# A change to a kernel

A Trainium2 kernel in Tile. Each change is traced through the code before it is run; then its result is given, and at the end why.

## The inputs

From the reference program:

~~~python
D_MODEL = 1024
BATCH = 1
SEQ = 1024
DEPTH = 1
HEAD_DIM = 64
W_FOX = (D_MODEL * 3 // 8) // HEAD_DIM * HEAD_DIM
N_HEADS_FOX = W_FOX // HEAD_DIM
CONV_CH = D_MODEL // 4
W_DIL = D_MODEL - W_FOX - CONV_CH
N_HEADS_DIL = W_DIL // HEAD_DIM
DILATION_PAIRS = ((128, 1), (512, 4), (2048, 16))
CONV_K = 31
FFN_CONV_K = 3
D_FF = ((8 * D_MODEL // 3 + 127) // 128) * 128
Q_BLOCK = 128
EPS = 1e-6
OFF_QA = 0
OFF_KA = OFF_QA + W_FOX
OFF_VA = OFF_KA + W_FOX
OFF_FA = OFF_VA + W_FOX
OFF_QB = OFF_FA + N_HEADS_FOX
OFF_KB = OFF_QB + W_DIL
OFF_VB = OFF_KB + W_DIL
OFF_GV = OFF_VB + W_DIL
OFF_GG = OFF_GV + CONV_CH
N_IN = OFF_GG + CONV_CH
kernel_name = 'hybrid_fox_dilated_conformer_convffn'
_first_inputs = setup_inputs
_narrow_inputs = setup_inputs
~~~

The reference program's inputs, by name, type and shape:

~~~text
x: float32 [1, 1024, 1024]
ln1_g: float32 [1, 1024]
w_in: float32 [1, 1024, 2822]
b_forget: float32 [1, 6]
g_out_fox: float32 [1, 384]
g_out_dil: float32 [1, 384]
conv_w: float32 [1, 31, 256]
conv_b: float32 [1, 256]
cnorm_g: float32 [1, 256]
cnorm_b: float32 [1, 256]
w_o: float32 [1, 1024, 1024]
ln2_g: float32 [1, 1024]
w_up: float32 [1, 1024, 5632]
ffn_conv_w: float32 [1, 3, 5632]
ffn_conv_b: float32 [1, 5632]
w_down: float32 [1, 2816, 1024]
g_final: float32 [1024]
~~~

## The kernel

This version passes the check below.

~~~python
from contextlib import ExitStack, nullcontext
import concourse.bass as bass
import concourse.tile as tile
from concourse import mybir
from concourse._compat import with_exitstack
F32 = mybir.dt.float32
F32R = mybir.dt.float32r
BF16 = mybir.dt.bfloat16
AF = mybir.ActivationFunctionType
ALU = mybir.AluOpType
PSUM = bass.MemoryType.PSUM
P = 128
S = 1024
D = 1024
DT = D // P
NT = S // P
HALF = 512
NFOX = 6
NPAIR = 3
DFF = 2816
NFF = DFF // P
EPS = 1e-6
W0, W1, W2, W3 = 1.0, 0.4, 1.4, 2.0
BIG = 1e30
NOUT1 = 8
N2 = 0
FE = (0, 6, 5, 4)
ORD = (1, 6, 7, 5, 4, 2, 3)
PARTS = ((0, 1, 2), (3, 4, 5), (6, 7, 8))
NPR = 9
LAST = 2 * NPR
NL = NFF - LAST
C_LN1, C_LN2, C_GF, C_GFOX, C_GDIL = 0, 8, 16, 24, 27
C_CB, C_CNG, C_CNB, C_CW = 30, 32, 34, 36
C_FW = C_CW + 62
C_FB = C_FW + 3 * 44
C_BF = C_FB + 44
N_PAR = C_BF + NFOX
@with_exitstack
def hybrid_trunk(ctx: ExitStack, tc: tile.TileContext, xT, par, win, wvf, wo, wup, wdn,
                 tri, ident, dtab, outT):
    nc = tc.nc
    V, A, G, T = nc.vector, nc.scalar, nc.gpsimd, nc.tensor
    cp = ctx.enter_context(tc.tile_pool(name="cp", bufs=1))
    wp = ctx.enter_context(tc.tile_pool(name="wp", bufs=4))
    ap_ = ctx.enter_context(tc.tile_pool(name="ap", bufs=16))
    dram = ctx.enter_context(tc.tile_pool(name="dram", bufs=1, space=bass.MemoryType.DRAM))
    A.preload_act_table_set("natural_log_exp_and_others")
    prm = cp.tile([P, N_PAR], F32, name="prm")
    g1c = cp.tile([P, DT], F32, name="g1c")
    A.dma_start(g1c, par[:, C_LN1:C_LN1 + DT])
    A.dma_start(prm, par)
    idf = cp.tile([P, P], F32, name="idf")
    A.dma_start(idf, ident)
    trf = cp.tile([P, P], F32, name="trf")
    A.dma_start(trf, tri)
    idb = cp.tile([P, P], BF16, name="idb")
    mkb = cp.tile([P, P], BF16, name="mkb")
    onf = cp.tile([P, P], F32, name="onf")
    V.memset(onf, 1.0)
    epst = cp.tile([P, 1], F32, name="epst")
    V.memset(epst, EPS)
    def ln_exp_set():
        tc.keep_in_program_order(A.preload_act_table_set("natural_log_exp_and_others"))
    def col(c):
        return prm[:, c:c + 1]
    def act_tile(name, dt=F32R):
        return ap_.tile([P, S], dt, tag="act", name=name, bufs=16)
    def pair_tile(name, shape=None, dt=F32R):
        return ap_.tile(shape or [P, S], dt, tag="pair", name=name, bufs=8)
    def load_w(src, kt, name, hi_eng=None, lo_eng=None):
        with tc.high_priority():
            raw = wp.tile([P, 4, P], F32, tag="raw", name=f"raw_{name}", bufs=2)
            nc.sync.dma_start(raw[:, 0:kt, :], src)
            hi = wp.tile([P, 4, P], F32R, tag="wh", name=f"wh_{name}", bufs=3)
            lo = wp.tile([P, 4, P], F32R, tag="wl", name=f"wl_{name}", bufs=3)
            if hi_eng is G:
                G.tensor_scalar(hi[:, 0:kt], raw[:, 0:kt], 1.0, 0.0, op0=ALU.mult, op1=ALU.add)
            elif hi_eng is V:
                V.tensor_copy(hi[:, 0:kt], raw[:, 0:kt])
            else:
                A.copy(hi[:, 0:kt], raw[:, 0:kt])
            (lo_eng or G).tensor_sub(lo[:, 0:kt], raw[:, 0:kt], hi[:, 0:kt].bitcast(F32))
        return [(hi[:, j, :], lo[:, j, :]) for j in range(kt)]
    def load_chunk(src, kt, name, **kw):
        w = []
        for k0 in range(0, kt, 4):
            n = min(4, kt - k0)
            w += load_w(src[:, k0:k0 + n, :], n, f"{name}_{k0}", **kw)
        return w
    def mm3(ps, w, x, sl, first, last):
        wh, wl = w
        xh, xl = x
        T.matmul(ps, lhsT=wh, rhs=xh[:, sl], start=first, stop=False)
        T.matmul(ps, lhsT=wh, rhs=xl[:, sl], start=False, stop=False)
        T.matmul(ps, lhsT=wl, rhs=xh[:, sl], start=False, stop=last)
    def mm_gen(ps, ws, xs, sl):
        n = len(ws)
        for i in range(n):
            mm3(ps, ws[i], xs[i], sl, i == 0, i == n - 1)
            yield
    def drain(gen):
        for _ in gen:
            pass
    def mm_all(ps, ws, xs, sl):
        drain(mm_gen(ps, ws, xs, sl))
    def colsum(ps, *srcs):
        for n, o in enumerate(srcs):
            T.matmul(ps, lhsT=onf, rhs=o, start=n == 0, stop=n == len(srcs) - 1)
    def rsqrt(out, ps, n_mean, v, t):
        V.tensor_scalar(v, ps, 1.0 / n_mean, EPS, op0=ALU.mult, op1=ALU.add)
        A.activation(t, v, AF.Ln)
        A.activation(out, t, AF.Exp, scale=-0.5)
        V.tensor_mul(t, out, out)
        V.tensor_mul(t, t, v)
        V.tensor_scalar(t, t, -0.5, 1.5, op0=ALU.mult, op1=ALU.add)
        V.tensor_mul(out, out, t)
    HS = [slice(0, HALF), slice(HALF, S)]
    with ExitStack() as cb_:
        bp = cb_.enter_context(tc.tile_pool(name="bp", bufs=1))
        ps1 = cb_.enter_context(tc.tile_pool(name="ps1", bufs=2, space=PSUM))
        def sp_tile(name, shape=None, dt=F32):
            return bp.tile(shape or [P, S], dt, tag="sp", name=name, bufs=4)
        def y_tile(name):
            return bp.tile([P, S], F32, tag="y", name=name, bufs=4)
        def mm_ps(name, n=HALF):
            return ps1.tile([P, HALF], F32, tag="mm", name=name, bufs=2)
        def s_ps(name):
            return ps1.tile([P, HALF], F32, tag="s", name=name, bufs=3)
        def pt_ps(name):
            return ps1.tile([P, HALF], F32, tag="pt", name=name, bufs=2)
        def half_rsqrt(out, ps, n_mean, name):
            v = bp.tile([P, HALF], F32, tag="ph", name=f"{name}v", bufs=2)
            t = bp.tile([P, HALF], F32, tag="pl", name=f"{name}t", bufs=2)
            rsqrt(out, ps, n_mean, v, t)
        w_first = [load_chunk(win[c], 8, f"w{c}", hi_eng=G if c == 12 else None) if False else None
                   for c in ()]
        order = (12, 14, 13, 15)
        xs = []
        acc = bp.tile([P, S], F32, tag="cbA", name="xacc", bufs=1)
        wq = [[], []]
        gps = [[mm_ps("gv0a"), mm_ps("gv0b")], [s_ps("gg0a"), s_ps("gg0b")]]
        sq = None
        for k in range(DT):
            xr = sp_tile(f"xr{k}")
            xh, xl = act_tile(f"xh{k}"), act_tile(f"xl{k}")
            parts = HS if k == 0 else [slice(0, S)]
            for n, sl in enumerate(parts):
                with tc.high_priority():
                    nc.sync.dma_start(xr[:, sl], xT[k][:, sl])
                if k in (0, 4):
                    for c in range(2) if k else (n,):
                        wq[c] += load_w(win[order[c]][:, k:k + 4, :], 4, f"w{order[c]}_{k}", hi_eng=G if k else V)
            for sl in parts:
                A.activation(xh[:, sl], xr[:, sl], AF.Identity, scale=g1c[:, k:k + 1])
                V.scalar_tensor_tensor(xl[:, sl], xr[:, sl], g1c[:, k:k + 1], xh[:, sl].bitcast(F32),
                                       op0=ALU.mult, op1=ALU.subtract)
            xs.append((xh, xl))
            for c in range(2):
                for i in range(2):
                    mm3(gps[c][i], wq[c][k], xs[k], HS[i], k == 0, k == DT - 1)
            if k == 0:
                A.activation(acc, xr, AF.Square)
            else:
                if k % 2 == 1:
                    sq = bp.tile([P, 2, S], F32, tag="VS", name=f"sq{k}", bufs=3)
                A.activation(sq[:, k % 2], xr, AF.Square)
                V.tensor_add(acc, acc, sq[:, k % 2])
        r1b = cp.tile([P, S], F32, tag="rb", name="r1b", bufs=1)
        for i in range(2):
            ps = pt_ps(f"r1ps{i}")
            colsum(ps, acc[:, HS[i]])
            half_rsqrt(r1b[:, HS[i]], ps, D, f"r1{i}")
        V.tensor_copy(idb, idf)
        V.tensor_scalar(mkb, trf, -BIG, BIG, op0=ALU.mult, op1=ALU.add)
        r1c = cp.tile([P, NT], F32, name="r1c")
        rps = pt_ps("r1cps")
        for t in range(NT):
            T.transpose(rps[:, 32 * t:32 * t + 32], r1b[0:32, P * t:P * t + P], idf[0:32, 0:32])
        V.tensor_copy(r1c, rps[:, 0:32 * NT].rearrange("p (t c) -> p t c", c=32)[:, :, 0])
        us = [y_tile(f"gv{c}") for c in range(2)]
        gsg = [y_tile(f"gg{c}") for c in range(2)]
        for i in range(2):
            A.copy(us[0][:, HS[i]], gps[0][i])
            V.tensor_copy(gsg[0][:, HS[i]], gps[1][i])
        V.tensor_mul(us[0], us[0], r1b)
        V.tensor_mul(gsg[0], gsg[0], r1b)
        yc = [bp.tile([P, S], F32, tag=f"yc{c}", name=f"yc{c}") for c in range(2)]
        def gates1():
            for dst, wi in ((us[1], 13), (gsg[1], 15)):
                w = load_chunk(win[wi], 8, f"w{wi}")
                for i in range(2):
                    ps = mm_ps(f"g{wi}_{i}")
                    mm_all(ps, w, xs, HS[i])
                    V.tensor_mul(dst[:, HS[i]], ps, r1b[:, HS[i]])
        def gate_mul(c):
            A.activation(gsg[c], gsg[c], AF.Sigmoid)
            ln_exp_set()
            V.tensor_mul(us[c], us[c], gsg[c])
        wv = []
        for g in range(4):
            raw = sp_tile(f"wvr{g}", [P, 2, 390])
            nc.sync.dma_start(raw, wvf[g])
            hi = pair_tile(f"wvh{g}", [P, 2, 390])
            lo = pair_tile(f"wvl{g}", [P, 2, 390])
            A.copy(hi, raw)
            (G if g % 2 else V).tensor_sub(lo, raw, hi.bitcast(F32))
            wv += [(hi[:, j, :], lo[:, j, :]) for j in range(2)]
        fg = cp.tile([P, NT, NFOX], F32, name="fg")
        VS = [bp.tile([P, NT, 4, 64], F32R, tag="VS", name=f"VS{p}", bufs=3) for p in range(NPAIR)]
        for t in range(NT):
            ps = mm_ps(f"vps{t}")
            sl = slice(P * t, P * t + P)
            for k in range(DT):
                (wh, wl), (xh, xl) = wv[k], xs[k]
                T.matmul(ps[:, 0:390], lhsT=xh[:, sl], rhs=wh, start=k == 0, stop=False)
                T.matmul(ps[:, 0:390], lhsT=xh[:, sl], rhs=wl, start=False, stop=False)
                T.matmul(ps[:, 0:390], lhsT=xl[:, sl], rhs=wh, start=False, stop=k == DT - 1)
            vf = bp.tile([P, 390], F32, tag="ev", name=f"vf{t}", bufs=2)
            A.activation(vf, ps[:, 0:390], AF.Identity, scale=r1c[:, t:t + 1])
            for p in range(NPAIR):
                src = vf[:, P * p:P * p + P].rearrange("p (h d) -> p h d", d=64)
                A.copy(VS[p][:, t, 0::3, :], src)
                G.tensor_sub(VS[p][:, t, 1:3, :], src, VS[p][:, t, 0::3, :].bitcast(F32))
            G.tensor_add(fg[:, t, :], vf[:, 384:390], prm[:, C_BF:C_BF + NFOX])
        def proj_q(pr, out):
            QA, QB = pair_tile(f"QA{pr}"), pair_tile(f"QB{pr}")
            out["Q"] = (QA, QB)
            w = load_chunk(win[pr if pr < 3 else pr + 3], 8, f"wq{pr}")
            for i in range(2):
                ps = mm_ps(f"qps{pr}_{i}")
                yield from mm_gen(ps, w, xs, HS[i])
                qs = bp.tile([P, HALF], F32, tag="ev", name=f"qs{pr}_{i}", bufs=2)
                V.scalar_tensor_tensor(qs, ps, -0.125, r1b[:, HS[i]], op0=ALU.mult, op1=ALU.mult)
                h = HS[i]
                A.copy(QA[0:64, h], qs[0:64])
                A.copy(QB[64:128, h], qs[64:128])
                G.tensor_sub(QA[64:128, h], qs[0:64], QA[0:64, h].bitcast(F32))
                G.tensor_sub(QB[0:64, h], qs[64:128], QB[64:128, h].bitcast(F32))
        def proj_k(pr, out):
            KA = pair_tile(f"KA{pr}")
            if pr in (2, 4):
                kk = bp.tile([P, 2, S], F32R, tag="VS", name=f"KBL{pr}", bufs=3)
                KB, KL = kk[:, 0, :], kk[:, 1, :]
            else:
                KB, KL = pair_tile(f"KB{pr}"), pair_tile(f"KL{pr}")
            out["K"], out["KL"] = (KA, KB), KL
            w = load_chunk(win[pr + 3 if pr < 3 else pr + 6], 8, f"wk{pr}")
            for i in range(2):
                ps = mm_ps(f"kps{pr}_{i}")
                for n, _ in enumerate(mm_gen(ps, w, xs, HS[i])):
                    yield
                    if i == 0 and n == 3:
                        out.pop("late", lambda: None)()
                ks = bp.tile([P, HALF], F32, tag="ev", name=f"ks{pr}_{i}", bufs=2)
                V.tensor_mul(ks, ps, r1b[:, HS[i]])
                h = HS[i]
                A.copy(KA[0:64, h], ks[0:64])
                A.copy(KB[64:128, h], ks[64:128])
                G.tensor_scalar(KA[64:128, h], ks[0:64], 1.0, 0.0, op0=ALU.mult, op1=ALU.add)
                G.tensor_scalar(KB[0:64, h], ks[64:128], 1.0, 0.0, op0=ALU.mult, op1=ALU.add)
                V.tensor_sub(KL[0:64, h], ks[0:64], KA[0:64, h].bitcast(F32))
                V.tensor_sub(KL[64:128, h], ks[64:128], KB[64:128, h].bitcast(F32))
        def proj_v(pr, out):
            VSp = bp.tile([P, NT, 4, 64], F32R, tag="VS", name=f"VS{pr}", bufs=3)
            out["V"] = VSp
            w = load_chunk(win[13 + pr], 8, f"wv{pr}")
            vss = []
            def turn_v(i, vs):
                tp = pt_ps(f"vtp{pr}_{i}")
                for j in range(4):
                    T.transpose(tp[:, P * j:P * j + P], vs[:, P * j:P * j + P], idf)
                src = tp.rearrange("p (t h d) -> p t h d", t=4, d=64)
                hi = VSp[:, 4 * i:4 * i + 4, 0::3, :]
                A.copy(hi, src)
                V.tensor_sub(VSp[:, 4 * i:4 * i + 4, 1:3, :], src, hi.bitcast(F32))
            for i in range(2):
                ps = mm_ps(f"vtps{pr}_{i}")
                yield from mm_gen(ps, w, xs, HS[i])
                vs = bp.tile([P, HALF], F32, tag="ev", name=f"vs{pr}_{i}", bufs=2)
                V.tensor_mul(vs, ps, r1b[:, HS[i]])
                if i == 1:
                    turn_v(0, vss[0])
                vss.append(vs)
            out["late"] = lambda: turn_v(1, vss[1])
        def proj(pr, out):
            yield from proj_q(pr, out)
            if pr >= 3:
                yield from proj_v(pr, out)
            else:
                out["V"] = VS[pr]
            yield from proj_k(pr, out)
        def attention(pr, a, bias, fox, y):
            Q, K, KL, VSp = a["Q"], a["K"], a["KL"], a["V"]
            steps = [(i, h) for i in range(NT // 2) for h in range(2)]
            ws = {}
            def scores(n):
                i, h = steps[n]
                ro = slice(64 * h, 64 * h + 64)
                nm = f"{pr}_{i}_{h}"
                ws[n] = []
                for j in range(2):
                    qi = 2 * i + j
                    nk = P * (qi + 1)
                    qsl = slice(P * qi, nk)
                    w = sp_tile(f"w{nm}_{j}")
                    mn = None
                    for c0 in range(0, nk, HALF):
                        m = min(HALF, nk - c0)
                        ks = slice(c0, c0 + m)
                        ps = s_ps(f"s{nm}_{j}_{c0}")
                        diag = fox and c0 + m == nk
                        T.matmul(ps[:, 0:m], lhsT=Q[h][:, qsl], rhs=K[h][:, ks], start=True, stop=False)
                        T.matmul(ps[:, 0:m], lhsT=Q[h][ro, qsl], rhs=KL[ro, ks], start=False, stop=not diag)
                        if diag:
                            T.matmul(ps[:, m - P:m], lhsT=mkb, rhs=idb, start=False, stop=True)
                        m2 = bp.tile([P, 1], F32, tag="mn", name=f"mn{nm}_{j}_{c0}", bufs=8)
                        b = bias[h][:, ks] if fox else bias[h][:, S - nk + c0:S - nk + c0 + m]
                        V.tensor_tensor_reduce(out=w[:, ks], in0=ps[:, 0:m], in1=b, scale=1.0,
                                               scalar=3.0e38 if mn is None else mn,
                                               op0=ALU.add, op1=ALU.min, accum_out=m2)
                        mn = m2
                    den = bp.tile([P, 1], F32, tag="den", name=f"den{nm}_{j}", bufs=4)
                    A.activation(w[:, 0:nk], w[:, 0:nk], AF.Exp, scale=-1.0, bias=mn, accum_out=den)
                    rd = bp.tile([P, 1], F32, tag="rd", name=f"rd{nm}_{j}", bufs=4)
                    V.reciprocal(rd, den)
                    G.tensor_scalar(w[:, 0:nk], w[:, 0:nk], rd, 1.0, op0=ALU.mult, op1=ALU.mult)
                    ws[n].append(w)
                    yield W0 if n < 2 else W1
            def turn(n, m):
                i, h = steps[n]
                nm = f"{pr}_{i}_{h}_{m}"
                blocks = [(2 * m, 0), (2 * m, 1), (2 * m + 1, 0), (2 * m + 1, 1)]
                if m == i:
                    blocks.pop(2)
                pt = pt_ps(f"pt{nm}")
                for b, (kt, j) in enumerate(blocks):
                    T.transpose(pt[:, P * b:P * b + P], ws[n][j][:, P * kt:P * kt + P], idf)
                w = P * len(blocks)
                ph = bp.tile([P, HALF], F32R, tag="ph", name=f"ph{nm}", bufs=2)
                pl = bp.tile([P, HALF], F32R, tag="pl", name=f"pl{nm}", bufs=2)
                A.copy(ph[:, 0:w], pt[:, 0:w])
                V.tensor_sub(pl[:, 0:w], pt[:, 0:w], ph[:, 0:w].bitcast(F32))
                return ph, pl
            def values(n, m, av, phl):
                i, h = steps[n]
                for kk in range(2):
                    kt = 2 * m + kk
                    vt = VSp[:, kt, 2 * h:2 * h + 2, :].rearrange("p f d -> p (f d)")
                    full = m < i or kk == 0
                    o = av[:, 0:256] if full else av[:, P:256]
                    r = slice(256 * kk, 256 * kk + 256 if full else 384)
                    T.matmul(o, lhsT=vt, rhs=phl[0][:, r], start=kt == 0, stop=False)
                    T.matmul(o, lhsT=vt, rhs=phl[1][:, r], start=False, stop=kt == 2 * i + 1)
            yield from scores(0)
            yield from scores(1)
            for n, (i, h) in enumerate(steps):
                ro = slice(64 * h, 64 * h + 64)
                rx = slice(64 - 64 * h, 128 - 64 * h)
                av = ps1.tile([P, 256], F32, tag="av", name=f"av{pr}_{i}_{h}", bufs=1)
                prev = None
                for m in range(i + 1):
                    cur = turn(n, m)
                    yield W2 if n + 2 < len(steps) else W3
                    if prev is not None:
                        values(n, m - 1, av, prev)
                    prev = cur
                if n + 2 < len(steps):
                    yield from scores(n + 2)
                values(n, i, av, prev)
                tmp = bp.tile([P, 256], F32, tag="yt", name=f"yt{pr}_{i}_{h}", bufs=1)
                A.copy(tmp[ro], av[rx])
                V.tensor_add(y[ro, 256 * i:256 * i + 256], av[ro], tmp[ro])
        def mix(main, fill, units):
            due = 0.0
            for weight in main:
                due += weight * units / (4 * W0 + 12 * W1 + 12 * W2 + 8 * W3)
                while due >= 1:
                    due -= 1
                    next(fill, None)
        at = {pr: {} for pr in range(6)}
        def small(name):
            return cp.tile([P, NT * NFOX], F32, name=name)
        fgv = fg.rearrange("p t h -> p (t h)")
        ab, z, t2, pl_ = small("lf_a"), small("lf_z"), small("lf_t"), small("lf_p")
        V.tensor_scalar(ab, fgv, -1.0, None, op0=ALU.mult)
        V.tensor_tensor(ab, ab, fgv, op=ALU.min)
        A.activation(z, ab, AF.Exp)
        V.tensor_scalar(t2, z, 2.0, None, op0=ALU.add)
        V.reciprocal(t2, t2)
        V.tensor_mul(z, z, t2)
        V.tensor_mul(t2, z, z)
        V.tensor_scalar(pl_, t2, 1.0 / 17, None, op0=ALU.mult)
        for n in (15, 13, 11, 9, 7, 5, 3):
            V.scalar_tensor_tensor(pl_, pl_, 1.0 / n, t2, op0=ALU.add, op1=ALU.mult)
        V.scalar_tensor_tensor(pl_, pl_, 1.0, z, op0=ALU.add, op1=ALU.mult)
        V.tensor_scalar(ab, fgv, 0.0, None, op0=ALU.min)
        V.scalar_tensor_tensor(ab, pl_, -2.0, ab, op0=ALU.mult, op1=ALU.add)
        def decay_sums():
            nn = NT * NFOX
            cps = pt_ps("cps")
            T.matmul(cps[:, 0:nn], lhsT=trf, rhs=ab, start=True, stop=False)
            for t in range(NT - 1):
                n = NT - 1 - t
                T.matmul(cps[:, NFOX * (t + 1):nn].rearrange("p (t h) -> p t h", h=NFOX), lhsT=onf,
                         rhs=ab[:, NFOX * t:NFOX * t + NFOX].rearrange("p (o h) -> p o h", o=1)
                         .broadcast_to([P, n, NFOX]), start=False, stop=t == NT - 2)
            csum = small("lf_c")
            V.tensor_copy(csum, cps[:, 0:nn])
            ctp = pt_ps("ctp")
            T.transpose(ctp[0:nn, 0:P], csum, idf)
            ct = cp.tile([nn, P], F32, name="ct")
            V.tensor_copy(ct, ctp[0:nn, 0:P])
            cd = dram.tile([NT, NFOX, P], F32, name="cd")
            nc.sync.dma_start(cd.rearrange("t h s -> (t h) s"), ct)
            return cd
        def decay(h):
            t = cp.tile([P, S], F32, tag="rb2", name=f"cb{h}", bufs=1) if h % 2 else \
                bp.tile([P, S], F32, tag="cbA", name=f"cb{h}", bufs=1)
            src = st["cd"][:, h, :].rearrange("(o t) s -> o t s", o=1)
            nc.sync.dma_start(t.rearrange("p (t s) -> p t s", s=P), src.broadcast_to([P, NT, P]))
            return t
        def conv_taps(c):
            wc, u, y = C_CW + 31 * c, us[c], yc[c]
            V.tensor_scalar(y, u, col(wc + 30), col(C_CB + c), op0=ALU.mult, op1=ALU.add)
            for d in range(1, 31):
                V.scalar_tensor_tensor(y[:, d:], u[:, 0:S - d], col(wc + 30 - d), y[:, d:],
                                       op0=ALU.mult, op1=ALU.add)
        def conv_norm(i):
            if True:
                ps = pt_ps(f"cmu{i}")
                colsum(ps, yc[0][:, HS[i]], yc[1][:, HS[i]])
                for c in range(2):
                    V.scalar_tensor_tensor(yc[c][:, HS[i]], ps, -1.0 / 256, yc[c][:, HS[i]],
                                           op0=ALU.mult, op1=ALU.add)
                q = [bp.tile([P, HALF], F32, tag="ph" if c else "pl", name=f"cq{i}{c}", bufs=2)
                     for c in range(2)]
                for c in range(2):
                    A.activation(q[c], yc[c][:, HS[i]], AF.Square)
                ps = pt_ps(f"cvar{i}")
                colsum(ps, *q)
                rb = bp.tile([P, HALF], F32, tag="ev", name=f"crb{i}", bufs=2)
                half_rsqrt(rb, ps, 256, f"cr{i}")
                for c in range(2):
                    G.tensor_mul(yc[c][:, HS[i]], yc[c][:, HS[i]], rb)
            for c in range(2) if i else ():
                A.activation(yc[c], yc[c], AF.Silu, scale=col(C_CNG + c), bias=col(C_CNB + c))
            if i:
                ln_exp_set()
        def group_norm(ys, i, name, eng):
            q = [bp.tile([P, HALF], F32, tag=("pl", "ph")[c % 2], name=f"{name}q{i}{c}", bufs=2)
                 for c in range(3)]
            for c in range(3):
                A.activation(q[c], ys[c][:, HS[i]], AF.Square)
            for c in range(1, 3):
                eng.tensor_add(q[0], q[0], q[c])
            ps = pt_ps(f"{name}ps{i}")
            colsum(ps, q[0])
            rb = bp.tile([P, HALF], F32, tag="ev", name=f"{name}r{i}", bufs=2)
            half_rsqrt(rb, ps, 384, f"{name}{i}")
            for c in range(3):
                eng.tensor_mul(ys[c][:, HS[i]], ys[c][:, HS[i]], rb)
        dil_tab = None
        yf, yd = [], []
        yhl = [None] * DT
        def split(dst, src, g=None, parts=(slice(0, S),)):
            if yhl[dst] is None:
                yhl[dst] = act_tile(f"yh{dst}"), act_tile(f"yl{dst}")
            h, l = yhl[dst]
            for sl in parts:
                if g is None:
                    A.copy(h[:, sl], src[:, sl])
                    G.tensor_sub(l[:, sl], src[:, sl], h[:, sl].bitcast(F32))
                else:
                    A.activation(h[:, sl], src[:, sl], AF.Identity, scale=col(g))
                    V.scalar_tensor_tensor(l[:, sl], src[:, sl], col(g), h[:, sl].bitcast(F32),
                                           op0=ALU.mult, op1=ALU.subtract)
        x1 = []
        def x1_tile(e):
            x1.append(pair_tile(f"x1_{e}", dt=F32))
            nc.sync.dma_start(x1[e], xT[e])
        CF = (6, 7, 0, 1, 2)
        def out1(e):
            x1_tile(e)
            w = load_chunk(wo[e][:, 6:8], 2, f"woc_{e}") + load_chunk(wo[e][:, 0:3], 3, f"wof_{e}")
            for i in range(2):
                ps = mm_ps(f"oc_{e}_{i}")
                yield from mm_gen(ps, w, [yhl[k] for k in CF], HS[i])
                V.tensor_add(x1[e][:, HS[i]], ps, x1[e][:, HS[i]])
        gate_mul(0)
        gates1()
        gate_mul(1)
        st = {}
        def fill1():
            yield from proj_q(2, at[2])
            conv_norm(0)
            at[2]["V"] = VS[2]
            yield from proj_k(2, at[2])
            conv_norm(1)
        def fill3():
            yield from proj_q(4, at[4])
            group_norm(yf, 0, "rf", G)
            yield from proj_v(4, at[4])
            group_norm(yf, 1, "rf", G)
            yield from proj_k(4, at[4])
        def last_fill():
            for e in range(3):
                yield from out1(e)
        drain(proj_q(0, at[0]))
        st["cd"] = decay_sums()
        at[0]["V"] = VS[0]
        drain(proj_k(0, at[0]))
        for pr in range(6):
            fox = pr < 3
            y = cp.tile([P, S], F32, tag="rb2", name="y4", bufs=1) if pr == 4 else y_tile(f"y{pr}")
            (yf if fox else yd).append(y)
            if fox:
                bias = [decay(2 * pr), decay(2 * pr + 1)]
            elif pr == 3:
                dil_tab = bp.tile([P, S], F32, tag="cbA", name="dil_tab", bufs=1)
                nc.sync.dma_start(dil_tab, dtab)
                bias = [dil_tab, dil_tab]
            if pr == 1:
                fill = fill1()
            elif pr == 3:
                fill = fill3()
            elif pr < 5:
                fill = proj(pr + 1, at[pr + 1])
            else:
                fill = last_fill()
            mix(attention(pr, at[pr], bias, fox, y), fill, (32, 32, 48, 48, 48, 30)[pr])
            drain(fill)
            if pr == 0:
                for c in range(2):
                    conv_taps(c)
            if pr == 4:
                for c in range(2):
                    split(6 + c, yc[c])
                for c in range(3):
                    split(c, yf[c], C_GFOX + c)
        for i in range(2):
            group_norm(yd, i, "rd", V)
            for c in range(3):
                split(3 + c, yd[c], C_GDIL + c, [HS[i]])
        for e in range(3, NOUT1):
            drain(out1(e))
        for e in range(NOUT1, DT):
            x1_tile(e)
    fp = ctx.enter_context(tc.tile_pool(name="fp", bufs=1, reuse_waits="tile"))
    ps2 = ctx.enter_context(tc.tile_pool(name="ps2", bufs=8, space=PSUM, reuse_waits="tile"))
    def bank(name):
        return ps2.tile([P, HALF], F32, tag="up", name=name, bufs=8)
    def cb_tile(name, shape=None, dt=F32):
        return fp.tile(shape or [P, 2, HALF], dt, tag="cb", name=name, bufs=12)
    def hid_tile(tag, name, shape=None, dt=F32R):
        return fp.tile(shape or [P, S], dt, tag="x", name=name, bufs=4)
    def ur_tile(name, shape=None):
        return fp.tile(shape or [P, S], F32, tag="ur", name=name, bufs=2)
    ring = []
    START = "RwwwwRw"
    def raw_tile(name, shape=None):
        ring.append(START[len(ring)] if len(ring) < len(START) else ring[-7])
        if ring[-1] == "R":
            return wp.tile(shape or [P, 4, P], F32, tag="raw", name=name, bufs=2)
        return fp.tile(shape or [P, 4, P], F32, tag="rw2", name=name, bufs=5)
    def load_res(src, kt, name):
        with tc.high_priority():
            raw = fp.tile([P, 4, P], F32, tag="rw2", name=f"raw_{name}", bufs=5)[:, 0:kt]
            nc.sync.dma_start(raw, src)
            t = cb_tile(f"res_{name}", [P, 2, 4, P], F32R)
            hi, lo = t[:, 0, 0:kt], t[:, 1, 0:kt]
            A.copy(hi, raw)
            G.tensor_sub(lo, raw, hi.bitcast(F32))
        return [(hi[:, j, :], lo[:, j, :]) for j in range(kt)]
    tb = [hid_tile("x", f"tb{k}", [P, 2, HALF], F32) for k in range(4)]
    acc2 = ur_tile("acc2")
    sq2 = ur_tile("sq2", [P, 2, HALF])
    r2b = cp.tile([P, S], F32, tag="rb", name="r2b", bufs=1)
    r2vt = cp.tile([P, 2, HALF], F32, tag="rb2", name="r2vt", bufs=1)
    comb = {}
    def half_pair(name, pool, dt=F32):
        if pool == "a":
            return ap_.tile([P, 2, HALF], dt, tag="act", name=name, bufs=16)
        return cb_tile(name, None, dt)
    def comb_tile(b, k, pool):
        comb[b, k] = half_pair(f"{b}_{k}", pool, F32R)
    def comb_split(b, k, src, eng):
        t = comb[b, k]
        A.copy(t[:, 0, :], src)
        eng.tensor_sub(t[:, 1, :], src, t[:, 0, :].bitcast(F32))
    def wsum(j, src=None, n=4):
        if src is None:
            src = {11: wup[j][:, 0:4], 12: wup[j][:, 4:8],
                   21: wup[NFF + j][:, 0:4], 22: wup[NFF + j][:, 4:8]}
        def tile_(name):
            return raw_tile(f"{name}_{j}")[:, 0:n]
        def block(b):
            t = tile_(f"a{b}")
            nc.sync.dma_start(t, src[b])
            return t
        with tc.high_priority() if j not in (0, 1) else nullcontext():
            a11, a21, a22 = block(11), block(21), block(22)
            s1 = tile_("s1")
            V.tensor_add(s1, a21, a22)
            s2 = tile_("s2")
            V.tensor_sub(s2, s1, a11)
            V.tensor_sub(a21, a11, a21)
            a12 = block(12)
            s4 = tile_("s4")
            V.tensor_sub(s4, a12, s2)
        return {1: a11, 2: a12, 3: s4, 4: a22, 5: s1, 6: s2, 7: a21}
    wod = {}
    def out2(e, i):
        ps = bank(f"o2_{e}_{i}")
        if i == 0 and e < 2:
            w = load_chunk(wo[e][:, 3:6], 3, f"od{e}")
        else:
            if e not in wod:
                wod[e] = load_res(wo[e][:, 3:6], 3, f"od{e}")
            w = wod[e]
        mm_all(ps, w, yhl[3:6], HS[i])
        x_ = x1[e][:, HS[i]]
        V.tensor_add(x_, ps, x_)
        q = sq2[:, e % 2, :] if e else acc2[:, HS[i]]
        A.activation(q, x_, AF.Square)
        if 0 < e < DT - 1:
            (V if e > 4 else G).tensor_add(acc2[:, HS[i]], acc2[:, HS[i]], q)
    def norm2(i):
        ps = bank(f"r2ps{i}")
        colsum(ps, acc2[:, HS[i]], sq2[:, 1, :])
        with tc.high_priority():
            rsqrt(r2b[:, HS[i]], ps, D, r2vt[:, 0, :], r2vt[:, 1, :])
    for e in range(DT):
        out2(e, 0)
    ws0 = wsum(0)
    r1w = load_res(wup[1][:, 0:4], 4, "u1a"), load_res(wup[1][:, 4:8], 4, "u1b")
    for b in ("b11", "b21"):
        for k in range(4):
            comb_tile(b, k, "a")
    g1 = [half_pair(f"g1_{k}", "aacc"[k]) for k in range(4)]
    for e in range(DT):
        out2(e, 1)
        if e == N2:
            norm2(0)
        A.activation(g1[e % 4][:, e // 4, :], x1[e][:, HS[1]], AF.Identity, scale=col(C_LN2 + e))
    for r, b in enumerate(("b11", "b21")):
        for k in range(4):
            V.scalar_tensor_tensor(tb[k][:, r, :], x1[4 * r + k][:, HS[0]], col(C_LN2 + 4 * r + k),
                                   r2b[:, HS[0]], op0=ALU.mult, op1=ALU.mult)
            comb_split(b, k, tb[k][:, r, :], G if k % 2 else V)
    PROD = {1: "b11", 2: "b21", 3: "b22", 4: "t4", 5: "t1", 6: "t2", 7: "t3"}
    FULL = slice(0, HALF)
    def wsplit(j, n, t, nk=4):
        with tc.high_priority():
            hi = wp.tile([P, 4, P], F32R, tag="wh", name=f"wh{j}_{n}", bufs=3)[:, 0:nk]
            lo = wp.tile([P, 4, P], F32R, tag="wl", name=f"wl{j}_{n}", bufs=3)[:, 0:nk]
            A.copy(hi, t)
            G.tensor_sub(lo, t, hi.bitcast(F32))
        return [(hi[:, k, :], lo[:, k, :]) for k in range(nk)]
    def prod(ps, n, w, late=False, x=None):
        x = x or [comb[PROD[n], k] for k in range(4)]
        x = [(t[:, 0, :], t[:, 1, :]) for t in x]
        if late:
            for k in range(4):
                T.matmul(ps, lhsT=w[k][0], rhs=x[k][0], start=k == 0, stop=False)
                T.matmul(ps, lhsT=w[k][1], rhs=x[k][0], start=False, stop=False)
            for k in range(4):
                T.matmul(ps, lhsT=w[k][0], rhs=x[k][1], start=False, stop=k == 3)
            return
        for k in range(len(w)):
            mm3(ps, w[k], x[k], FULL, k == 0, k == len(w) - 1)
    def early(j, ws, w, then=lambda: None):
        X, X2 = bank(f"x{j}"), bank(f"xx{j}")
        prod(X, 1, w[0])
        then()
        prod(X2, 2, w[1])
        return dict(m={1: X, 2: X2}, ws=ws)
    pre = {0: early(0, ws0, [wsplit(0, n, ws0[n]) for n in (1, 2)], lambda: norm2(1)),
           1: early(1, None, r1w)}
    b11, b21 = [[tb[k][:, r, :] for k in range(4)] for r in range(2)]
    b12, b22 = [[g1[k][:, r, :] for k in range(4)] for r in range(2)]
    g2 = [half_pair(f"g2_{k}", "a") for k in range(4)]
    t3, t2 = [[g2[k][:, r, :] for k in range(4)] for r in range(2)]
    r2h = r2b[:, HS[1]]
    COMB = (("t3", "aacc"), ("t2", "cccc"), ("b22", "cccc"), ("t1", "aaaa"), ("t4", "aacc"))
    for b, pools in COMB:
        for k in range(4):
            comb_tile(b, k, pools[k])
    for k in range(4):
        (G if k % 2 else V).tensor_sub(t3[k], b22[k], b12[k])
    for k in range(4):
        V.tensor_mul(t3[k], t3[k], r2h)
        G.tensor_mul(b22[k], b22[k], r2h)
    for k in range(4):
        V.tensor_add(t2[k], t3[k], b11[k])
        comb_split("t3", k, t3[k], V)
    t1, t4 = b12, b21
    for k in range(4):
        V.tensor_sub(t1[k], b22[k], t2[k])
        G.tensor_sub(t4[k], t2[k], b21[k])
        comb_split("b22", k, b22[k], G)
        comb_split("t2", k, t2[k], V)
    for k in range(4):
        comb_split("t1", k, t1[k], V)
    for k in range(4):
        comb_split("t4", k, t4[k], V if k % 2 else G)
    free = {"a": 0, "c": 0}
    place = {("b11", k): "a" for k in range(4)} | {("b21", k): "a" for k in range(4)}
    for b, pools in COMB:
        place |= {(b, k): pools[k] for k in range(4)}
    def slot_tile(name, shape, dt=F32):
        pool = max(free, key=lambda p: free[p])
        assert free[pool] > 0
        free[pool] -= 1
        if pool == "a":
            return ap_.tile(shape, dt, tag="act", name=name, bufs=16), pool
        return cb_tile(name, shape, dt), pool
    def x_tile(name):
        return fp.tile([P, 2, HALF], F32, tag="x", name=name, bufs=4)
    td = [dram.tile([P, 7, HALF], F32, tag=f"td{p}", name=f"td{p}") for p in range(NPR)]
    hd = [dram.tile([P, S], F32, tag=f"hd{p}", name=f"hd{p}") for p in range(NL)]
    def up(j, pre=None, order=ORD, then=lambda n: None):
        ws = pre["ws"] if pre else wsum(j)
        urg, urv = ur_tile(f"urg{j}"), ur_tile(f"urv{j}")
        sc = cp.tile([P, 2, HALF], F32, tag="rb2", name=f"sc{j}", bufs=1)
        u1, u2 = sc[:, 0, :], sc[:, 1, :]
        h0, h1, g0, g1 = urv[:, HS[0]], urv[:, HS[1]], urg[:, HS[0]], urg[:, HS[1]]
        M = dict(pre["m"]) if pre else {}
        rules = [
            (1, (), lambda: A.copy(u1, M[1])),
            (5, (), lambda: A.copy(h1, M[5])),
            (2, (0,), lambda: V.tensor_add(g0, M[2], u1)),
            (6, (0,), lambda: V.tensor_add(u2, M[6], u1)),
            (7, (3,), lambda: V.tensor_add(h0, M[7], u2)),
            (5, (1, 4), lambda: V.tensor_add(u2, u2, h1)),
            (5, (5,), lambda: V.tensor_add(h1, h1, h0)),
            (4, (6,), lambda: V.tensor_sub(h0, h0, M[4])),
            (3, (5,), lambda: V.tensor_add(g1, M[3], u2)),
        ]
        done = set()
        def evict():
            for n, (m, need, f) in enumerate(rules):
                if n not in done and m in M and done.issuperset(need):
                    f()
                    done.add(n)
        for n in (7, 6, 3, 5, 4) if pre else order:
            w = wsplit(j, n, ws[n])
            M[n] = bank(f"m{n}_{j}")
            prod(M[n], n, w, late=j == 0)
            evict()
            then(n)
            if later:
                later.pop(0)()
        assert len(done) == len(rules)
        gate(j, urg, urv)
    cvs, later = {}, []
    def gate(j, urg, urv):
        cg = cp.tile([P, S], F32, tag="rb", name=f"cg{j}", bufs=1)
        cvs[j] = x_tile(f"cv{j}")
        cv = cvs[j].rearrange("p i s -> p (i s)")
        for ur, cc, ch in ((urg, cg, j), (urv, cv, NFF + j)):
            wc = C_FW + 3 * ch
            A.activation(cc, ur, AF.Identity, scale=col(wc + 2), bias=col(C_FB + ch))
            for d in (1, 2):
                V.scalar_tensor_tensor(cc[:, d:], ur[:, 0:S - d], col(wc + 2 - d), cc[:, d:],
                                       op0=ALU.mult, op1=ALU.add)
        A.activation(cg, cg, AF.Silu)
        V.tensor_mul(cv, cv, cg)
        if j >= LAST:
            nc.sync.dma_start(hd[j - LAST], cv)
        elif j % 2:
            p, b1, b2 = j // 2, cvs.pop(j - 1), cvs.pop(j)
            b11, b12, b21, b22 = b1[:, 0], b1[:, 1], b2[:, 0], b2[:, 1]
            ta, tb = x_tile(f"ta{p}"), x_tile(f"tb{p}")
            t2, t3, t1, t4 = ta[:, 0], ta[:, 1], tb[:, 0], tb[:, 1]
            later.extend([lambda: None] * 4 + [
                lambda: G.tensor_sub(t3, b22, b12),
                lambda: nc.sync.dma_start(td[p][:, 0, :], b11),
                lambda: (G.tensor_sub(t1, b12, b11), nc.sync.dma_start(td[p][:, 5:7, :], b2)),
                lambda: G.tensor_add(t2, t3, b11),
                lambda: G.tensor_sub(t4, t2, b21),
                lambda: nc.sync.dma_start(td[p][:, 1:3, :], ta),
                lambda: nc.sync.dma_start(td[p][:, 3:5, :], tb),
            ])
    hc = {}
    jobs = [(g, n, p) for g in range(len(PARTS)) for n in ORD for p in PARTS[g]]
    loaded = {}
    def feed():
        while jobs and sum(free.values()):
            g, n, p = jobs.pop(0)
            i = ORD.index(n)
            c = (i + 1) // 2
            if (p, c) not in loaded:
                t = loaded[p, c] = x_tile(f"tr{p}_{c}")
                if c:
                    nc.sync.dma_start(t, td[p][:, 2 * c - 1:2 * c + 1, :])
                else:
                    nc.sync.dma_start(t[:, 0], td[p][:, 0, :])
            src = loaded[p, c][:, (i + 1) % 2 if c else 0]
            t, pool = slot_tile(f"hc{p}_{n}", [P, 2, HALF], F32R)
            hc[p, n] = t, pool
            A.copy(t[:, 0, :], src)
            (V if (i + p) % 2 else G).tensor_sub(t[:, 1, :], src, t[:, 0, :].bitcast(F32))
    def release(n):
        for k in range(4):
            free[place[PROD[n], k]] += 1
        feed()
    up(0, pre[0])
    pre[1]["ws"] = wsum(1)
    up(1, pre[1])
    for j in range(2, NFF - 1):
        up(j)
    up(NFF - 1, then=release)
    ln_exp_set()
    us_ = [ur_tile(f"u2_{m}", [P, 2, HALF]) for m in range(2)]
    for g, prs in enumerate(PARTS):
        nk = len(prs)
        k0 = 2 * prs[0]
        for m in range(4):
            ka, kb = slice(k0, k0 + nk), slice(k0 + nk, k0 + 2 * nk)
            ws = wsum(f"d{g}_{m}", {11: wdn[m][:, ka], 12: wdn[m][:, kb],
                                    21: wdn[m + 4][:, ka], 22: wdn[m + 4][:, kb]}, nk)
            u2 = us_[m // 2][:, m % 2, :]
            c11, c12, c21, c22 = [x1[m + 4 * r][:, HS[i]] for r in range(2) for i in range(2)]
            for n in ORD:
                w = wsplit(f"d{g}_{m}", n, ws[n], nk)
                ps = bank(f"d{n}_{g}_{m}")
                prod(ps, n, w, x=[hc[p, n][0] for p in prs])
                with tc.high_priority():
                    if n == 1 and g == 0:
                        A.copy(u2, ps)
                    for c in {1: (c11, u2), 2: (c11,), 3: (c12,), 4: (), 5: (c12, c22), 6: (u2,), 7: (c21, c22)}[n]:
                        if (n, g) != (1, 0) or c is not u2:
                            V.tensor_add(c, ps, c)
                    if n == 4:
                        V.tensor_sub(c21, c21, ps)
                if m == 3:
                    for p in prs:
                        free[hc[p, n][1]] += 1
                    feed()
            if g == len(PARTS) - 1:
                for c in (c12, c21, c22):
                    G.tensor_add(c, c, u2)
    def late_tile(name, shape, dt=F32):
        return ap_.tile(shape, dt, tag="act", name=name, bufs=16)
    hlast = []
    for j in range(NL):
        raw = x_tile(f"hr{j}").rearrange("p i s -> p (i s)")
        nc.sync.dma_start(raw, hd[j])
        hh, hl = (slot_tile(f"h{n}{j}", [P, S], F32R)[0] for n in "hl")
        hlast.append((hh, hl))
        for h in HS:
            A.copy(hh[:, h], raw[:, h])
            (G if j % 2 else V).tensor_sub(hl[:, h], raw[:, h], hh[:, h].bitcast(F32))
    wl_ = []
    for e in range(DT):
        wt = slot_tile(f"wl{e}", [P, 2, 4, P], F32R)[0]
        raw = raw_tile(f"rl{e}")[:, 0:NL]
        nc.sync.dma_start(raw, wdn[e][:, LAST:NFF, :])
        A.copy(wt[:, 0, 0:NL], raw)
        (G if e % 2 else V).tensor_sub(wt[:, 1, 0:NL], raw, wt[:, 0, 0:NL].bitcast(F32))
        wl_.append([(wt[:, 0, k, :], wt[:, 1, k, :]) for k in range(NL)])
    QW, QN = 256, S // 256
    def finish(q, fa, sq):
        qsl = slice(QW * q, QW * q + QW)
        ps = bank(f"fps{q}")
        colsum(ps[:, 0:QW], fa[:, 0, :], sq)
        rf_ = fa[:, 1, :]
        rsqrt(rf_, ps[:, 0:QW], D, fa[:, 2, :], fa[:, 3, :])
        for g in range(2):
            o = slot_tile(f"fo{q}_{g}", [P, 4, QW])[0]
            for e4 in range(4):
                x_ = x1[4 * g + e4][:, qsl]
                if e4 < 3 - (g and q == QN - 1):
                    V.scalar_tensor_tensor(o[:, e4, :], x_, col(C_GF + 4 * g + e4), rf_,
                                           op0=ALU.mult, op1=ALU.mult)
                else:
                    G.tensor_mul(o[:, e4, :], x_, rf_)
            nc.sync.dma_start(outT[4 * g:4 * g + 4, :, qsl].rearrange("e p s -> p e s"), o)
    todo = None
    assert sum(free.values()) == 12
    free.update(a=12, c=8)
    for q in range(QN):
        qsl = slice(QW * q, QW * q + QW)
        fa = slot_tile(f"fa{q}", [P, 4, QW])[0]
        fs = slot_tile(f"fs{q}", [P, 4, QW])[0]
        facc = fa[:, 0, :]
        dl = []
        for e in range(DT):
            dl.append(bank(f"dl{q}_{e}"))
            if q == 0:
                for k in range(NL - 1):
                    mm3(dl[e][:, 0:QW], wl_[e][k], hlast[k], qsl, k == 0, False)
        for e in range(DT):
            ps = dl[e][:, 0:QW]
            for k in range(NL - 1 if q == 0 else 0, NL):
                mm3(ps, wl_[e][k], hlast[k], qsl, k == 0, k == NL - 1)
            x_ = x1[e][:, qsl]
            with tc.high_priority() if q == QN - 1 else nullcontext():
                V.tensor_add(x_, ps, x_)
                sq = facc
                if e > 0:
                    sq = fs[:, e % 4, :]
                A.activation(sq, x_, AF.Square)
                if 0 < e < DT - 1:
                    (V if q == QN - 1 and e > 5 else G).tensor_add(facc, facc, sq)
            if e % 4 == 3 or (q, e) == (QN - 1, DT - 2):
                A.activation(x_, x_, AF.Identity, scale=col(C_GF + e))
            if e == FE[q] and todo is not None:
                finish(*todo)
        todo = (q, fa, sq)
    finish(*todo)
def kernel(x, ln1_g, w_in, b_forget, g_out_fox, g_out_dil, conv_w, conv_b, cnorm_g, cnorm_b,
           w_o, ln2_g, w_up, ffn_conv_w, ffn_conv_b, w_down, g_final):
    import numpy as np
    import concourse.bacc as bacc
    from concourse.bass_utils import run_bass_kernel_spmd
    def arr(a):
        return np.asarray(a, dtype=np.float32)
    def cols(v):
        return arr(v).reshape(-1, P).T
    def chunks(w):
        k, n = w.shape
        return np.ascontiguousarray(w.reshape(k // P, P, n // P, P).transpose(2, 1, 0, 3))
    wi = arr(w_in)[0]
    blocks = [wi[:, 0:384], wi[:, 384:768], wi[:, 1158:1542], wi[:, 1542:1926],
              wi[:, 2310:2566], wi[:, 2566:2822], wi[:, 1926:2310]]
    win = chunks(np.concatenate(blocks, axis=1))
    wvf = np.ascontiguousarray(wi[:, 768:1158].reshape(4, 2, P, 390).transpose(0, 2, 1, 3))
    wo = chunks(arr(w_o)[0])
    wup = chunks(arr(w_up)[0])
    wdn = chunks(arr(w_down)[0])
    order = [2 * p + r for g in PARTS for r in range(2) for p in g] + list(range(LAST, NFF))
    wdn = np.ascontiguousarray(wdn[:, :, order, :])
    par = np.concatenate([
        cols(ln1_g), cols(ln2_g), cols(g_final), cols(g_out_fox), cols(g_out_dil),
        cols(conv_b), cols(cnorm_g), cols(cnorm_b),
        arr(conv_w)[0].T.reshape(2, P, 31).transpose(1, 0, 2).reshape(P, 62),
        arr(ffn_conv_w)[0].T.reshape(44, P, 3).transpose(1, 0, 2).reshape(P, 132),
        cols(ffn_conv_b),
        np.broadcast_to(arr(b_forget)[0], (P, NFOX)),
    ], axis=1)
    xT = np.ascontiguousarray(arr(x)[0].T.reshape(DT, P, S))
    idx = np.arange(P)
    tri = (idx[:, None] <= idx[None, :]).astype(np.float32)
    delta = (S - P) + idx[:, None] - np.arange(S)[None, :]
    mult = ((delta >= 0) & (delta <= 128)).astype(np.int64) \
        + ((delta >= 0) & (delta <= 512) & (delta % 4 == 0)) \
        + ((delta >= 0) & (delta <= 2048) & (delta % 16 == 0))
    dtab = np.where(mult > 0, -np.log(np.maximum(mult, 1)), BIG).astype(np.float32)
    ins = dict(xT=xT, par=np.ascontiguousarray(par), win=win, wvf=wvf, wo=wo, wup=wup, wdn=wdn,
               tri=tri, ident=np.eye(P, dtype=np.float32), dtab=dtab)
    nc = bacc.Bacc("TRN2", target_bir_lowering=False, num_devices=1)
    aps = {k: nc.dram_tensor(f"in_{k}", v.shape, F32, kind="ExternalInput").ap() for k, v in ins.items()}
    aps["outT"] = nc.dram_tensor("outT", (DT, P, S), F32, kind="ExternalOutput").ap()
    with tile.TileContext(nc) as tc:
        hybrid_trunk(tc, **aps)
    r = run_bass_kernel_spmd(nc, [{f"in_{k}": v for k, v in ins.items()}], core_ids=[0])
    return np.ascontiguousarray(r.results[0]["outT"].reshape(D, S).T).reshape(1, S, D)
~~~

## The check

Each version is built for the chip and then run in the instruction-level simulator with its race detector on. The run must end, and the outputs must be finite and agree with the reference within bounds. A version can fail by a data race, a semaphore race, a deadlock, NaN or inf, wrong values, a read of memory that it has not written, or a refusal by the build. The simulator fills memory that was never written with NaN and refuses most reads of bytes that still belong to an earlier tile. Tile gives a tile its slot at its first write; tiles of one tag take their slots in the order in which the code first writes them, while other ready work may be reordered; a deadlock over slots is found when the kernel is built.

## Change 1, to the kernel above

~~~diff
--- before.py
+++ after.py
@@ -697,7 +697,7 @@
     t1, t4 = b12, b21
     for k in range(4):
         V.tensor_sub(t1[k], b22[k], t2[k])
-        G.tensor_sub(t4[k], t2[k], b21[k])
+        V.tensor_sub(t4[k], t2[k], b21[k])
         comb_split("b22", k, b22[k], G)
         comb_split("t2", k, t2[k], V)
     for k in range(4):
@@ -773,12 +773,12 @@
             b11, b12, b21, b22 = b1[:, 0], b1[:, 1], b2[:, 0], b2[:, 1]
             ta, tb = x_tile(f"ta{p}"), x_tile(f"tb{p}")
             t2, t3, t1, t4 = ta[:, 0], ta[:, 1], tb[:, 0], tb[:, 1]
-            later.extend([lambda: None] * 4 + [
-                lambda: G.tensor_sub(t3, b22, b12),
+            later.extend([lambda: None] * 5 + [
+                lambda: V.tensor_sub(t3, b22, b12),
                 lambda: nc.sync.dma_start(td[p][:, 0, :], b11),
-                lambda: (G.tensor_sub(t1, b12, b11), nc.sync.dma_start(td[p][:, 5:7, :], b2)),
-                lambda: G.tensor_add(t2, t3, b11),
-                lambda: G.tensor_sub(t4, t2, b21),
+                lambda: (V.tensor_sub(t1, b12, b11), nc.sync.dma_start(td[p][:, 5:7, :], b2)),
+                lambda: V.tensor_add(t2, t3, b11),
+                lambda: V.tensor_sub(t4, t2, b21),
                 lambda: nc.sync.dma_start(td[p][:, 1:3, :], ta),
                 lambda: nc.sync.dma_start(td[p][:, 3:5, :], tb),
             ])
~~~

### Trace

1. Hunks.
- Hunk 1: `t4[k] = t2[k] - b21[k]` moves from GpSimd to VectorE. `t4` is `b21`, i.e. `tb[k][:, 1, :]` (tag "x"); `t2` is `g2[k][:, 1, :]` (tag "act").
- Hunk 2: in `gate`, the padding of `later` goes from 4 to 5 empty entries, so an odd `j` queues 12 entries instead of 11. Four elementwise ops on `ta`, `tb`, `b1`, `b2` (tag "x", bufs=4) move to VectorE. The stores into `td[p]` slots 0, 5:7, 1:3, 3:5 shift by one pop.

2. Operand legality. All moved operands are F32 SBUF views of [128, 512] starting at partition 0. The Trainium skill, "VectorE: DVE Perf Modes", ties its hang to two SBUF inputs starting in different quadrants; both start in quadrant 0. In hunk 1 the output equals input `b21[k]` exactly, element for element, and `tensor_tensor` has no two-port mode. `t2[k]` is written by `V.tensor_add(t2[k], t3[k], b11[k])` before; `comb_split("t4", ...)` reads after. Legal, same values.

3. Pops. `if later: later.pop(0)()` runs once per product in `up`: 5 pops for j=0,1 (queue empty), 7 per call for j≥2 (`ORD` has 7 entries). `gate` extends for odd j < LAST = 18.

4. Old count. `gate(1)` queues 11. `up(2)` pops 7, `up(3)` pops the last 4, and three pops find nothing. Two `up` calls give 14 pops between extends.

5. New count. Entries: 1–5 empty, 6 `t3`, 7 store `b11`, 8 `t1` and store `b2`, 9 `t2`, 10 `t4`, 11 store `ta`, 12 store `tb`. `up(2)` pops 1–7, then `gate(2)` runs. `up(3)` pops 8–12 in its first five products; 12 ≤ 14, so the queue is empty before `gate(3)`. Middle trip: `gate(9)` queues, `up(10)` pops 7, `up(11)` pops 5. Last trip: `gate(17)` (p=8) queues, `up(18)` pops 7, `up(19)` pops 5. `feed` first runs in `up(21)` through `release`, so all seven slots of every `td[p]` are traced as written before `tr{p}_{c}` reads them. No backlog, no missing store.

6. What crosses `gate(even)`? Old: entries 5, 6, 7 were `t3`, store `b11`, `t1`, so `ta` and `tb` were both first written inside `up(2)`, before `cv2`. New: `t3` (first write of `ta`) is still in `up(2)`, but `t1`, the first write of `tb`, lands at the first pop of `up(3)`, after `gate(2)` has written `cv2` by `A.activation(cc, ur, ...)`. The first-write order of tag "x" changes from cv0, cv1, ta0, tb0, cv2, cv3 to cv0, cv1, ta0, cv2, tb0, cv3. Does four slots still suffice?

7. Slots of "x" by hand, p=0. The prologue tiles `tb0..tb3` are last read by `comb_split("t4", ...)`, which depends on no later "x" tile, so they free. cv0, cv1, ta0 take three slots. Old: tb0 takes the fourth; cv2 waits for cv0 or cv1 to free, which needs only `ta` and `tb`, both held. Closed cycle absent.

8. New: cv2 is written before tb0 and takes the fourth slot. Live: cv0 (`b1`), cv1 (`b2`), ta0, cv2. tb0 needs a fifth or a release. Each release in turn:
- cv0: its readers include `V.tensor_sub(t1, b12, b11)`, which is the first write of tb0 itself.
- cv1: readers are `t3`, the store of `b2`, and `V.tensor_sub(t4, t2, b21)`, which writes `tb[:, 1]` and so needs tb0's slot.
- ta0: `t4` reads `t2 = ta[:, 0]`, again needing tb0's slot.
- cv2: its readers are the lambdas queued by `gate(3)`, which write ta1 and tb1 and read cv3; these are later first writes of the same tag, behind tb0.
Every holder waits on tb0's slot, and tb0 waits on a holder.

9. Can reordering rescue it? `t1` has its inputs ready long before cv2 is computed, but tiles of one tag are first written in the order the code writes them, and the slot comes at that write, not at `x_tile(f"tb{p}")`. The code now writes cv2 first. `reuse_waits="tile"` on `fp` adds no slot; `bufs=4` fixes the count. The cycle stands on every schedule.

10. Remaining places. The same order recurs for each p up to 8 (cv16, cv17, ta8, cv18, tb8); at p=8 cv18 frees by its `hd` store, but p=0 comes first. PSUM banks, shapes and space are untouched, and semaphores are generated from the traced accesses.

11. Weighing. The engine moves are legal and the queue drains in time, so values would be right if the kernel ran. The slot cycle on tag "x" at tb0 is certain and precedes any execution. Forecast: a deadlock over slots, found when the kernel is built.

Verdict before the run: it deadlocks (chance of passing: 6 in 100).

### Result

The version deadlocked.

~~~text
DeadlockException: Deadlock detected!
Tile tb0_6433 (needed by I-6628, InstTensorTensor from kernel.py::779) is waiting for a slot of tag 'x' of pool 'fp' (bufs=4); all of that tag's slots are held by cv0_6301, cv1_6423, cv2_6583, ta0_6432.
Tile urg4_6771 (needed by I-6883, InstTensorTensor from kernel.py::732) is waiting for a slot of tag 'ur' of pool 'fp' (bufs=2); all of that tag's slots are held by urv3_6608, urv4_6772.
Tile sc5_6931 (needed by I-6949, InstTensorCopy from kernel.py::730) is waiting for a slot of tag 'rb2' of pool 'cp' (bufs=1); all of that tag's slots are held by sc4_6773.
Tile a12_7_7247 (needed by I-7248, InstDMACopy from kernel.py::599) is waiting for a slot of tag 'raw' of pool 'wp' (bufs=2); all of that tag's slots are held by a11_7_7236, a12_6_7089.
Tile m3_5_7052 (needed by I-7053, InstMatmult from kernel.py::94) is waiting for a slot of tag 'up' of pool 'ps2' (bufs=8); all of that tag's slots are held by m1_5_6936, m2_4_6870, m2_5_7034, m3_4_6889, m4_5_7015, m5_5_6994, m6_5_6956, m7_5_6975.
Tile wh6_7_7132 (needed by I-7134, InstTensorCopy from kernel.py::657) is waiting for a slot of tag 'wh' of pool 'wp' (bufs=3); all of that tag's slots are held by wh5_3_7048, wh6_1_7096, wh6_6_7114.
Tile a22_7_7240 (needed by I-7241, InstDMACopy from kernel.py::599) is waiting for a slot of tag 'rw2' of pool 'fp' (bufs=5); all of that tag's slots are held by a21_6_7080, a21_7_7238, a22_6_7082, s1_6_7084, s4_6_7091.
If the tiles on a line above must be live at the same time, raise bufs= for their tag or give some of them another tag.
  line 956, in kernel: with tile.TileContext(nc) as tc:
~~~

## Trying a fix

Steps 6 to 8 found this fault: the message's tb0_6433 is refused a slot of tag 'x' (bufs=4) held by cv0_6301, cv1_6423, cv2_6583 and ta0_6432. The `* 5` padding caused it; four entries put `t1` before `cv2`, while every engine move stays.

~~~diff
--- before.py
+++ after.py
@@ -774,5 +774,5 @@
             ta, tb = x_tile(f"ta{p}"), x_tile(f"tb{p}")
             t2, t3, t1, t4 = ta[:, 0], ta[:, 1], tb[:, 0], tb[:, 1]
-            later.extend([lambda: None] * 5 + [
+            later.extend([lambda: None] * 4 + [
                 lambda: V.tensor_sub(t3, b22, b12),
                 lambda: nc.sync.dma_start(td[p][:, 0, :], b11),
~~~

With four empty entries, `t1` is the seventh pop and runs inside `up(2)`, so `tb0` takes the fourth slot before `gate(2)` first writes `cv2`. Then `t2` and `t4` need no new slot, and `cv0` and `cv1` can free for later tiles. The same holds for every pair. The remaining risk is that `t2` and `t4` now share VectorE with the conv of `cv2`; that conv is not ready until they release a slot, so they should be scheduled first. Chance of passing: 91 in 100.

The patched version passed the check.

The run confirms that `[lambda: None] * 4` cures the slot fault with the VectorE moves kept; the patched version was not run on a chip. It gives up the one-pop delay. Correction: "until they release a slot" overstates, since `cv0` can free once `t1`, `t2` and the store of `b11` are done; `t4` reads `b21`, in `cv1`, and need not precede that conv. With five entries, moving the `t1` entry ahead of the `b11` store is another place, untested.

## Why change 1 failed

The rule is Tile's slot rule as the check states it: a tile gets its slot at its first write, and tiles of one tag are first written in code order. Before the change, the shorter padding put the first write of `tb` before `gate` wrote the next `cv`, whose wait could end. After it, five tiles had to be live in four slots, so no schedule in that write order could finish.

On a chip. The build stops while the instructions are being ordered, so no program exists and nothing reaches a chip.

The trace in hindsight. Step 6 found the changed first-write order on tag "x", and step 8 decided the case. Step 8's reader lists for cv1 and cv2 leave out the in-place reads inside `gate` itself; those need no slot for tb0, so the conclusion stands. The counts in steps 4 to 6 hold.

Step 9 rested partly on the builder's handling of `reuse_waits="tile"`, which is not printed; the message settles it, showing the tag's slots all held. The patched version keeps the VectorE moves, which settles step 2 for the simulator only. The drain of twelve entries in step 5 is not run in the simulator, since the patched version queues 11.

To carry over. When a change moves writes earlier or later, as by padding a queue such as `later`, recount which first writes cross another first write of the same pool tag. Then list the tiles live at that point against `bufs`, checking whether any access that a holder still awaits needs the waiting tile, directly or through a first write that must come after it.
